# Start-up of the projection phase: retimed first loads and warm-up, and a one-pair look-ahead in the transposed-block evacuation on the Scalar and Vector engines

A Trainium2 kernel in raw Bass, reviewed for correctness before it was run.

## The reference

~~~python
import math
import jax, jax.numpy as jnp
from jax import lax
import numpy as np
D_MODEL = 1024
BATCH = 1
SEQ = 2048
DEPTH = 1
DEC_BATCH = 8
DEC_SEQ = 4
PAST_LEN = 2048
PAGE_SIZE = 128
W_GROUP = D_MODEL // 4
D_MIX = 4 * W_GROUP
N_HEADS = 4
HEAD_DIM = W_GROUP // N_HEADS
N_IN_COLS = 9 * W_GROUP
CONV_A = 4
CONV_B = 3
RGLRU_C = 8.0
POOL_WINDOWS = (2, 4, 8, 16)
POOL_BUF = max(POOL_WINDOWS) - 1
POOL_GROUP = W_GROUP // len(POOL_WINDOWS)
D_FF = 4 * D_MODEL
Q_BLOCK = 128
SB_BIAS_INIT = -7.0
ALPHA = (2.0 * DEPTH) ** 0.25
BETA = (8.0 * DEPTH) ** -0.25
LN_EPS = 1e-5
kernel_name = "hybrid_parallel_heads_decode_step"
def layer_norm(x, g, b):
    xf = x.astype(jnp.float32)
    mu = jnp.mean(xf, -1, keepdims=True)
    var = jnp.mean(jnp.square(xf - mu), -1, keepdims=True)
    return ((xf - mu) * lax.rsqrt(var + LN_EPS) * g + b).astype(x.dtype)
def causal_conv(u, buf, w):
    width = w.shape[0]
    T = u.shape[1]
    ext = jnp.concatenate([buf.astype(u.dtype), u], axis=1)
    y = sum(w[j] * ext[:, j:j + T] for j in range(width))
    return y, ext[:, -(width - 1):]
def rglru(xc, h0, wa, ba, wx, bx, lam):
    B, T, _ = xc.shape
    xh = xc.reshape(B, T, N_HEADS, HEAD_DIM)
    r = jax.nn.sigmoid(jnp.einsum('bthi,hij->bthj', xh, wa).reshape(B, T, W_GROUP) + ba)
    i = jax.nn.sigmoid(jnp.einsum('bthi,hij->bthj', xh, wx).reshape(B, T, W_GROUP) + bx)
    log_a = -RGLRU_C * r.astype(jnp.float32) * jax.nn.softplus(-lam.astype(jnp.float32))
    a = jnp.exp(log_a)
    b = jnp.sqrt(-jnp.expm1(2.0 * log_a)) * (i * xc).astype(jnp.float32)
    def combine(c1, c2):
        a1, b1 = c1
        a2, b2 = c2
        return a1 * a2, a2 * b1 + b2
    a_cum, b_cum = lax.associative_scan(combine, (a, b), axis=1)
    h = a_cum * h0.astype(jnp.float32)[:, None, :] + b_cum
    return h.astype(xc.dtype), h[:, -1].astype(xc.dtype)
def pool_mixer(p, buf, p0, w_pool, scale):
    B, T, _ = p.shape
    ext = jnp.concatenate([buf.astype(p.dtype), p], axis=1)
    extf = ext.astype(jnp.float32)
    cs = jnp.concatenate([jnp.zeros_like(extf[:, :1]), jnp.cumsum(extf, axis=1)], axis=1)
    upper = cs[:, POOL_BUF + 1:]
    pos = p0 + jnp.arange(T)
    outs = []
    for g, w in enumerate(POOL_WINDOWS):
        sl = slice(g * POOL_GROUP, (g + 1) * POOL_GROUP)
        lower = cs[:, POOL_BUF + 1 - w:POOL_BUF + 1 - w + T, sl]
        cnt = jnp.minimum(w, pos + 1).astype(jnp.float32)[None, :, None]
        outs.append((upper[..., sl] - lower) / cnt)
    pooled = jnp.concatenate(outs, axis=-1)
    d = (pooled - p.astype(jnp.float32)).astype(p.dtype).reshape(B, T, len(POOL_WINDOWS), POOL_GROUP)
    y = jnp.einsum('btgi,gij->btgj', d, w_pool).reshape(B, T, W_GROUP) * scale
    return y, ext[:, -POOL_BUF:]
def sb_block(q, k, v, q_start, sb_bias):
    Tq, Tk = q.shape[1], k.shape[1]
    z = jnp.einsum('bqhd,bkhd->bhqk', q.astype(jnp.float32), k.astype(jnp.float32)) * (HEAD_DIM ** -0.5)
    z = z + sb_bias.astype(jnp.float32)[None, :, None, None]
    qpos = q_start + jnp.arange(Tq)
    kpos = jnp.arange(Tk)
    mask = kpos[None, :] < qpos[:, None]
    l = jnp.where(mask, jax.nn.log_sigmoid(-z), 0.0)
    later = jnp.flip(jnp.cumsum(jnp.flip(l, -1), -1), -1) - l
    w = jnp.where(mask, jnp.exp(jax.nn.log_sigmoid(z) + later), 0.0)
    return jnp.einsum('bhqk,bkhd->bqhd', w, v.astype(jnp.float32)).astype(q.dtype)
def stick_breaking(q, k_all, v_all, p0, sb_bias):
    T = q.shape[1]
    outs = []
    for qs in range(0, T, Q_BLOCK):
        qe = min(T, qs + Q_BLOCK)
        outs.append(sb_block(q[:, qs:qe], k_all[:, :p0 + qe], v_all[:, :p0 + qe], p0 + qs, sb_bias))
    return jnp.concatenate(outs, axis=1)
def mixer_layer(x, past_k, past_v, h0, buf_a, buf_b, buf_p, p0,
                w_in, conv_a_w, conv_a_b, lru_wa, lru_ba, lru_wx, lru_bx, lru_lambda,
                conv_b_w, sb_bias, pool_w, pool_scale, w_out):
    B, T, _ = x.shape
    proj = x @ w_in
    xa, ga, xb, gb, gc, q, k, v, xp = jnp.split(proj, 9, axis=-1)
    xc, new_buf_a = causal_conv(xa, buf_a, conv_a_w)
    xc = xc + conv_a_b
    ha, new_h = rglru(xc, h0, lru_wa, lru_ba, lru_wx, lru_bx, lru_lambda)
    ya = ha * jax.nn.gelu(ga)
    uc, new_buf_b = causal_conv(gc * xb, buf_b, conv_b_w)
    yb = gb * uc
    qh = q.reshape(B, T, N_HEADS, HEAD_DIM)
    kh = k.reshape(B, T, N_HEADS, HEAD_DIM)
    vh = v.reshape(B, T, N_HEADS, HEAD_DIM)
    if past_k is None:
        k_all, v_all = kh, vh
    else:
        k_all = jnp.concatenate([past_k.astype(kh.dtype), kh], axis=1)
        v_all = jnp.concatenate([past_v.astype(vh.dtype), vh], axis=1)
    yc = stick_breaking(qh, k_all, v_all, p0, sb_bias).reshape(B, T, W_GROUP)
    yd, new_buf_p = pool_mixer(xp, buf_p, p0, pool_w, pool_scale)
    out = jnp.concatenate([ya, yb, yc, yd], axis=-1) @ w_out
    return out, (kh, vh, new_h, new_buf_a, new_buf_b, new_buf_p)
def sq_relu_mlp(x, w1, w2):
    return jnp.square(jax.nn.relu(x @ w1)) @ w2
def trunk(x, p0, cache_k, cache_v, page_table, states, weights):
    (ln_in_g, ln_in_b, w_in, conv_a_w, conv_a_b, lru_wa, lru_ba, lru_wx, lru_bx, lru_lambda,
     conv_b_w, sb_bias, pool_w, pool_scale, w_out, ln1_g, ln1_b, w_ff1, w_ff2, ln2_g, ln2_b) = weights
    h_s, a_s, b_s, p_s = states
    x = layer_norm(x, ln_in_g, ln_in_b)
    new = []
    for l in range(DEPTH):
        if page_table is None:
            pk = pv = None
        else:
            nb, npg = page_table.shape
            pk = cache_k[l][page_table].reshape(nb, npg * PAGE_SIZE, N_HEADS, HEAD_DIM)
            pv = cache_v[l][page_table].reshape(nb, npg * PAGE_SIZE, N_HEADS, HEAD_DIM)
        mix, st = mixer_layer(x, pk, pv, h_s[l], a_s[l], b_s[l], p_s[l], p0,
                              w_in[l], conv_a_w[l], conv_a_b[l], lru_wa[l], lru_ba[l], lru_wx[l],
                              lru_bx[l], lru_lambda[l], conv_b_w[l], sb_bias[l], pool_w[l], pool_scale[l],
                              w_out[l])
        x = layer_norm(ALPHA * x + mix, ln1_g[l], ln1_b[l])
        x = layer_norm(ALPHA * x + sq_relu_mlp(x, w_ff1[l], w_ff2[l]), ln2_g[l], ln2_b[l])
        new.append(st)
    stacked = [jnp.stack([s[j] for s in new]) for j in range(6)]
    return x, stacked
def setup_inputs(seed: int = 0) -> dict:
    key = jax.random.key(seed)
    ks = iter(jax.random.split(key, 48))
    def nrm(shape, s):
        return jax.random.normal(next(ks), shape, jnp.float32) * s
    n_pages = PAST_LEN // PAGE_SIZE
    n_pool = (DEC_BATCH * n_pages * 5) // 4
    page_table = jax.random.permutation(next(ks), n_pool)[:DEC_BATCH * n_pages]
    page_table = page_table.reshape(DEC_BATCH, n_pages).astype(jnp.int32)
    u = jax.random.uniform(next(ks), (DEPTH, W_GROUP), jnp.float32, 0.9, 0.999)
    lru_lambda = jnp.log(u) - jnp.log1p(-u)
    return {
        "x_prompt": nrm((BATCH, SEQ, D_MODEL), 1.0),
        "x_sample": nrm((DEC_BATCH, DEC_SEQ, D_MODEL), 1.0),
        "cache_k": nrm((DEPTH, n_pool, PAGE_SIZE, N_HEADS, HEAD_DIM), 1.0),
        "cache_v": nrm((DEPTH, n_pool, PAGE_SIZE, N_HEADS, HEAD_DIM), 1.0),
        "state_rglru_h": nrm((DEPTH, DEC_BATCH, W_GROUP), 0.5),
        "state_conv_a": nrm((DEPTH, DEC_BATCH, CONV_A - 1, W_GROUP), 1.0),
        "state_conv_b": nrm((DEPTH, DEC_BATCH, CONV_B - 1, W_GROUP), 1.0),
        "state_pool": nrm((DEPTH, DEC_BATCH, POOL_BUF, W_GROUP), 1.0),
        "page_table": page_table,
        "ln_in_g": 1.0 + nrm((D_MODEL,), 0.02),
        "ln_in_b": nrm((D_MODEL,), 0.02),
        "w_in": nrm((DEPTH, D_MODEL, N_IN_COLS), D_MODEL ** -0.5),
        "conv_a_w": nrm((DEPTH, CONV_A, W_GROUP), CONV_A ** -0.5),
        "conv_a_b": nrm((DEPTH, W_GROUP), 0.01),
        "lru_wa": nrm((DEPTH, N_HEADS, HEAD_DIM, HEAD_DIM), HEAD_DIM ** -0.5),
        "lru_ba": nrm((DEPTH, W_GROUP), 0.01),
        "lru_wx": nrm((DEPTH, N_HEADS, HEAD_DIM, HEAD_DIM), HEAD_DIM ** -0.5),
        "lru_bx": nrm((DEPTH, W_GROUP), 0.01),
        "lru_lambda": lru_lambda,
        "conv_b_w": nrm((DEPTH, CONV_B, W_GROUP), CONV_B ** -0.5),
        "sb_bias": SB_BIAS_INIT + nrm((DEPTH, N_HEADS), 0.1),
        "pool_w": nrm((DEPTH, len(POOL_WINDOWS), POOL_GROUP, POOL_GROUP), POOL_GROUP ** -0.5),
        "pool_scale": 1.0 + nrm((DEPTH, W_GROUP), 0.02),
        "w_out": nrm((DEPTH, D_MIX, D_MODEL), BETA * D_MIX ** -0.5),
        "ln1_g": 1.0 + nrm((DEPTH, D_MODEL), 0.02),
        "ln1_b": nrm((DEPTH, D_MODEL), 0.02),
        "w_ff1": nrm((DEPTH, D_MODEL, D_FF), BETA * D_MODEL ** -0.5),
        "w_ff2": nrm((DEPTH, D_FF, D_MODEL), BETA * D_FF ** -0.5),
        "ln2_g": 1.0 + nrm((DEPTH, D_MODEL), 0.02),
        "ln2_b": nrm((DEPTH, D_MODEL), 0.02),
    }
def reference(x_prompt, x_sample, cache_k, cache_v, state_rglru_h, state_conv_a, state_conv_b, state_pool,
              page_table, ln_in_g, ln_in_b, w_in, conv_a_w, conv_a_b, lru_wa, lru_ba, lru_wx, lru_bx,
              lru_lambda, conv_b_w, sb_bias, pool_w, pool_scale, w_out, ln1_g, ln1_b, w_ff1, w_ff2, ln2_g, ln2_b):
    weights = (ln_in_g, ln_in_b, w_in, conv_a_w, conv_a_b, lru_wa, lru_ba, lru_wx, lru_bx, lru_lambda,
               conv_b_w, sb_bias, pool_w, pool_scale, w_out, ln1_g, ln1_b, w_ff1, w_ff2, ln2_g, ln2_b)
    B = x_prompt.shape[0]
    dt = x_prompt.dtype
    prompt_states = (jnp.zeros((DEPTH, B, W_GROUP), dt),
                     jnp.zeros((DEPTH, B, CONV_A - 1, W_GROUP), dt),
                     jnp.zeros((DEPTH, B, CONV_B - 1, W_GROUP), dt),
                     jnp.zeros((DEPTH, B, POOL_BUF, W_GROUP), dt))
    y_prompt, sp = trunk(x_prompt, 0, None, None, None, prompt_states, weights)
    sample_states = (state_rglru_h, state_conv_a, state_conv_b, state_pool)
    past_len = page_table.shape[1] * PAGE_SIZE
    y_sample, ss = trunk(x_sample, past_len, cache_k, cache_v, page_table, sample_states, weights)
    return (y_prompt, y_sample, sp[0], sp[1], ss[0], ss[1], sp[2], ss[2], sp[3], ss[3], sp[4], ss[4], sp[5], ss[5])
_drawn_inputs = setup_inputs
def setup_inputs(seed=0):
    import zlib
    import numpy as np
    out = dict(_drawn_inputs(seed))
    spreads = {}
    factors = {'cache_k': 6.439,
     'cache_v': 5.132,
     'lru_ba': 22.691,
     'lru_bx': 8.0,
     'sb_bias': 8.0,
     'pool_scale': 27.862,
     'ln1_g': 7.765,
     'ln1_b': 7.541,
     'ln2_g': 7.448,
     'ln2_b': 7.98}
    for name, (base, spread) in spreads.items():
        noise = np.random.default_rng([zlib.crc32(name.encode()), seed]).standard_normal(out[name].shape)
        drawn = base * np.exp(spread * noise) if base else spread * noise
        out[name] = __import__('jax').numpy.asarray(drawn.astype(out[name].dtype))
    for name, factor in factors.items():
        out[name] = (out[name] * factor).astype(out[name].dtype)
    return out
~~~

## The kernel before

This version passed the check below.

Parts that the change does not touch are left out, as marked.

~~~python
from contextlib import ExitStack, contextmanager
import numpy as np
import concourse.bass as bass
from concourse import mybir
F32 = mybir.dt.float32
F32R = mybir.dt.float32r
I32 = mybir.dt.int32
ACT = mybir.ActivationFunctionType
ALU = mybir.AluOpType
P = 128
D = 1024
KT = D // P
SEQ = 2048
DECB, DECT = 8, 4
SMP = DECB * DECT
TOK = SEQ + SMP
BLK = 416
NB = TOK // BLK
ROW = 104
NR = BLK // ROW
NC_IN = 18
FT = 32
HF = FT // 2
NN = 8
D1 = 4
PRO = KT + NN
SA_, SB_ = 0, HF - NN
SC_ = SB_ + HF
SD_ = SC_ + HF
SE_ = SD_ + D1
SD2 = SE_ + KT
SN_ = SD2 + HF - D1
STEPS = SN_ + NN
LAST = STEPS - KT - NN
TOTAL = PRO + (NB - 1) * STEPS + LAST
HD = 64
NH = 4
PAGE = 128
NPG = 16
PAST = NPG * PAGE
RING = 4
QT = SEQ // P
AHEAD = 2
ZB = 3
CHW = 512
ALPHA = 2.0 ** 0.25
LINES = 256
HALF = KT // 2 * P
ODD = 2 * HALF + BLK * 4 % LINES // 4
WT = ODD + 2 * HALF
X_AT = 0
W_AT = (0, 64, 192)
EPS = 1e-5
RC = 8.0
BUFA, BUFB, BUFP = 3, 2, 15
WINDOWS = (2, 4, 8, 16)
XA, GA, XB, GB, GC, Q, K, V, XP = range(9)
ORDER = [(g, c) for g in (XA, GA, XB, GC, GB, XP, K, V, Q) for c in (0, 1)]
AT = {gc: n for n, gc in enumerate(ORDER)}
K0 = AT[K, 0]
PCW, PCB, PBA, PBX, PLAM, PBW, PSC, PINV, NPV = 0, 4, 5, 6, 7, 8, 11, 12, 13
SO_H, SO_A, SO_B, SO_P = 0, 1 + DECB, 1 + DECB + BUFA * (1 + DECB), 1 + DECB + (BUFA + BUFB) * (1 + DECB)
SO_N = (1 + DECB) * (1 + BUFA + BUFB + BUFP)
ROW_PARTS = ((0, 96), (96, ROW))
GROUPS = [(a, min(a + P, BLK)) for a in range(0, BLK, P)]
NATB = NR * NB
XFB = NB * KT // 2
CONST_ALL = 16 * 18
# ... lines 69 to 109 left out
STEPS_B = FT + FT + KT
PRE = KT + 2
N_STEPS = PRE + NB * STEPS_B - KT
CH = SEQ // CHW
SETS = [(c, h, a) for c in range(CH) for h in range(NH) for a in range(c, -1, -1)]
N_SETS, N_UNITS = len(SETS), 4 * len(SETS)
FIRST = [SETS.index((c, h, c)) for c in range(CH) for h in range(NH)]
FINAL = [SETS.index((c, h, 0)) for c in range(CH) for h in range(NH)]
ALONE = 20
SLOTS = N_UNITS + 4
SHARE = (50, 50, SLOTS - ALONE - 100)
SLOT_AT = {}
# ... lines 122 to 125 left out
STAT_AT = {base_of(b) + r: (b + 1, which) for b in range(NB - 1) for which, r in enumerate((65, 67))}
KORD = (0, 1, 2, 3, 6, 7, 4, 5)
NEED = (4, 8, 12, 16, 16)
GRP = 4
FIN = NC_IN - GRP
P_STEPS = [(p, b) for b in range(NB) for p in range(GRP)]
P_STEPS += [(p, b) for p in range(GRP, FIN) for b in range(NB)]
P_STEPS += [(p, b) for b in range(NB) for p in range(FIN, NC_IN) if b < NB - 1 or p < NC_IN - 2]
N_P = len(P_STEPS)
P_AT = {pb: j for j, pb in enumerate(P_STEPS)}
FIN_AT = P_AT[FIN, 0]
STG = 4
STORES = [16 * len(range(u, N_P, STG)) for u in range(STG)]
PORD = [(XA, 0), (GA, 0), (XA, 1), (GA, 1), (XB, 0), (GC, 0), (GB, 0), (XP, 0), (XB, 1), (GC, 1), (GB, 1), (XP, 1)] + [
    (g, c) for g in (K, Q, V) for c in (0, 1)]
P_OF = {gc: p for p, gc in enumerate(PORD)}
A_AT = {21 + 3 * n: n for n in range(2 * NB)}
B_AT = {j: n for n, j in enumerate((37, 40, 43, 46, 49, 55, 57, 59, 61, 63))}
D_AT = {j: n for n, j in enumerate((50, 52, 54, 56, 58, 60, 62, 64, 66, 68))}
SPLIT = {16: 4, 17: 5, 24: 6, 29: 7, 34: 8, 39: 9, 44: 10, 49: 11, 54: 12, 59: 13, 64: 14, 66: 15, 67: 16, 69: 17, 84: 18, 86: 19}
SLOT_OF = {14: 0, 15: 3, 16: 2, 17: 1, 18: 2, 19: 0}
FREED = {4: 0, 5: 1, 14: 12, 15: 3, 16: 2, 17: 13, 18: 16, 19: 14}
A_IN = [16 * (2 * (n // 2 + 1) + 2 * len([m for m in range(n % 2, n + 1, 2) if m % NB == NB - 1])) for n in range(2 * NB)]
B_IN = [16 * (3 * (n + 1) + (n + 1) // NB) for n in range(2 * NB)]
D_IN = [16 * (n // 2 + 1 + 2 * len([m for m in range(n % 2, n + 1, 2) if m % NB == NB - 1])) for n in range(2 * NB)]
LASTW = SEQ - (NB - 1) * BLK
SUNITS = 2 * 4 * DECB
K_AT, V_AT = 10, 33
# ... lines 154 to 162 left out
V_AT_STEP = {78: 0, 81: 1, 83: 2}
V_AT_SLOT = {24: 3, 40: 4, 60: 5, 80: 6, 110: 7}
# ... lines 165 to 168 left out
TOPS = [t for t in range(N_UNITS) if SETS[t // 4][0] == SETS[t // 4][2]]
# ... lines 170 to 177 left out
def build(nc, x_all, w_all, pvec, lnp, rows2, gates_a, gates_x, poolw, sbh, sbr, masks, ident_d, ck, cv, ptab,
          st_h, st_a, st_b, st_p, y_out, kv_out, so_out):
    ctx = ExitStack()
    with ctx:
        def sb(name, shape, dt=F32, stack=ctx):
            return stack.enter_context(nc.sbuf_tensor(name, shape, dt))
# ... lines 184 to 188 left out
        def sem(name):
            return ctx.enter_context(nc.semaphore(name))
        proj_d = nc.dram_tensor("proj_scratch", (NC_IN, P, TOK), F32, kind="Internal").ap()
        x1_d = nc.dram_tensor("x1_scratch", (KT, P, TOK), F32, kind="Internal").ap()
        vt_d = nc.dram_tensor("v_scratch", (CH, 2, P, 2, 4 * P), F32, kind="Internal").ap()
        y_d = nc.dram_tensor("mixed_scratch", (KT, P, TOK), F32, kind="Internal").ap()
        PS = ctx.enter_context(nc.psum_tensor("PS", [P, 8, 512], F32))
# ... lines 196 to 241 left out
        with ExitStack() as e1:
# ... lines 243 to 245 left out
            xf2 = sb("x_full_2", [P, 4, BLK], F32, e1)
        def x_hi(b):
            return xearly[:, b, 0, :, :] if b < 2 else xlate[:, b - 2, 0, :, :]
        def x_lo(b):
            return xearly[:, b, 1, :, :] if b < 2 else xlate[:, b - 2, 1, :, :]
        def x_full(b, k, n=1):
            t = xf2 if b < NB - 1 and k >= 4 else xf
            return t[:, k % 4:k % 4 + n, :] if n > 1 else t[:, k % 4, :]
# ... lines 254 to 400 left out
        s_lve, s_lsd, s_lny, s_xfin = sem("ln_eps_added"), sem("ln_root_made"), sem("ln_scaled"), sem("x_residual_made")
        def place_free(eng, other, b, k):
            i = k // 2
            if b == NB - 1 and k < 2:
# ... lines 405 to 447 left out
        def _(sp):
            n_const = [0]
            def const(dst, src):
                sp.dma_start(dst, src).then_inc(s_const, 16)
                n_const[0] += 16
            def load_raw(p):
                if p in (2, 3):
                    spare = x23[:, 1, p - 2, :, :].rearrange("p k t -> p (k t)")
                    sp.dma_start(spare[:, 0:KT * P], w_all[AT[PORD[p]]]).then_inc(s_raw2[p - 2], 16)
                    return
                if p >= 4:
                    sp.wait_ge(s_wl, p - 3 if p < 6 else p - 1)
                sp.dma_start(raw[:, p % 2, :], w_all[AT[PORD[p]] if p < NC_IN else p]).then_inc(s_raw[p % 2], 16)
            def load_rows(b):
                if b >= 2:
                    sp.wait_ge(s_bt, (b - 1) * KT)
                for j, (first, last) in enumerate(GROUPS):
                    sp.dma_start(x_rows(b)[0:last - first, j, :], x_all[b * BLK + first:b * BLK + last]).then_inc(
                        s_xin[b % 2] if b else s_xr0[j], 16)
            def store_x1(b, k):
                sp.wait_ge(s_xfa, b * 4 + k // 2 + 1)
                sp.wait_ge(s_xfd, b * 4 + k // 2 + 1)
                sp.dma_start(x1_d[k:k + 2, :, b * BLK:(b + 1) * BLK].rearrange("k p t -> p k t"), x_full(b, k, 2)).then_inc(s_t1st[k // 2], 16)
            def store_stage(j):
                p, b = P_STEPS[j]
                g, c = PORD[p]
                dst = kv_out[2 * (g == V) + c] if g in (K, V) else proj_d[AT[g, c]]
                sp.wait_ge(s_ev1, j + 1)
                sp.dma_start(dst[:, b * BLK:(b + 1) * BLK], stage[:, j % STG, :]).then_inc(s_stg[j % STG], 16)
            load_rows(0)
            const(ident[:, :], ident_d)
            const(ln_gb[:, :, :], lnp)
            load_raw(0)
            load_raw(1)
            load_rows(1)
            load_raw(2)
            load_raw(3)
            for k in range(0, KT, 2):
                store_x1(0, k)
            load_rows(2)
            const(pv[:, :, :], pvec)
            const(mask[:, :], masks)
            const(bias_h[:, 0:NH], sbh)
            const(bias_h[:, NH:NH + 1], sbr)
            load_raw(4)
            for b in range(NB - 1):
                if b:
                    store_stage(b * GRP - 1)
                store_stage(b * GRP)
                if b == 0:
                    load_raw(5)
                store_stage(b * GRP + 1)
                if b == 0:
                    store_stage(b * GRP + 2)
                store_x1(b + 1, 0)
                store_x1(b + 1, 2)
                if b:
                    store_stage(b * GRP + 2)
# ... lines 506 to 581 left out
            def load_y(b):
                if b == 1:
                    sp.wait_ge(s_bt, NB * KT + KT)
                if b > 1:
                    sp.wait_ge(s_out, 16 * NR * (b - 1))
# ... lines 587 to 684 left out
        def _(pe):
            def turn_back(b, k):
# ... lines 687 to 689 left out
                if k >= 4 or b:
                    pe.wait_ge(s_xfd if k % 2 else s_xfa, b * 4 + (k - 4) // 2 + 1)
                for j, (first, last) in enumerate(GROUPS):
                    n = last - first
                    ins = pe.transpose(PS[:, 4 + k % 4, first:last], x_rows(b)[0:n, j, k * P:(k + 1) * P], ident[0:n, 0:n])
                ins.then_inc(s_bt, 1)
            def project(j, amid=(), turned=()):
                p, b = P_STEPS[j]
# ... lines 698 to 701 left out
                for k in range(KT):
                    if p == 0:
                        pe.wait_ge(s_xl, b * KT + k + 1)
                    if k == KT // 2:
                        if j in V_AT_STEP:
                            turn_v(V_AT_STEP[j])
                        for tau in amid:
                            attention(tau)
                        for d in turned:
                            turn_back(1, d)
                    w_h, w_l = w_at(wp_hi(p), k), w_at(wp_lo(p), k)
                    pe.matmul(out, w_h, x_hi(b)[:, k, :], start=(k == 0), stop=False)
                    pe.matmul(out, w_h, x_lo(b)[:, k, :], start=False, stop=False)
                    ins = pe.matmul(out, w_l, x_hi(b)[:, k, :], start=False, stop=(k == KT - 1))
                ins.then_inc(s_pst, 1)
            def project_two():
                for k in range(KT):
                    pe.wait_ge(s_xl, k + 1)
                    for p in range(2):
                        if k == 0:
                            pe.wait_ge(s_wh, p + 1)
                        out, w_h = PS[:, p, 0:BLK], w_at(wp_hi(p), k)
                        pe.matmul(out, w_h, x_hi(0)[:, k, :], start=(k == 0), stop=False)
                        pe.matmul(out, w_h, x_lo(0)[:, k, :], start=False, stop=False)
                for p in range(2):
                    pe.wait_ge(s_wl, p + 1)
                    for k in range(KT):
                        ins = pe.matmul(PS[:, p, 0:BLK], w_at(wp_lo(p), k), x_hi(0)[:, k, :], start=False, stop=(k == KT - 1))
                    ins.then_inc(s_pst, 1)
            pe.wait_ge(s_zero, 1)
            pe.wait_ge(s_xr0[2], 16)
            for _ in range(4):
                pe.matmul(PS[:, 7, 0:BLK], x23[:, 0, 0, 0, 0:P], x23[:, 0, 0, 0, :], start=True, stop=True)
            pe.wait_ge(s_const, 32)
            for k in range(KT):
                turn_back(0, k)
            project_two()
            for b in range(NB):
                for p in range(GRP):
                    if 0 < b < NB - 1 and p >= 2:
                        for k in range(4 * p - 8, 4 * p - 4):
                            turn_back(b + 1, k)
                    if b or p >= 2:
                        project(b * GRP + p, turned=range(4) if b == 0 and p == 3 else ())
                    if b == 0 and p == 3:
                        for k in range(4, KT):
                            turn_back(1, k)
            def a_gates(n):
                pe.wait_ge(s_axc, n + 1)
                for what in (0, 1):
                    if n:
                        pe.wait_ge(s_agev, 2 * n - 1 + what)
                    pe.matmul(PS[:, 6 + what, 0:BLK], gsel[:, n // NB, what, :], axc[:, n % 2, :], start=True, stop=True).then_inc(s_agp, 1)
            def d_product(n):
                pe.wait_ge(s_dmean, n + 1)
                if n:
                    pe.wait_ge(s_dev, n)
                pe.matmul(PS[:, 5, 0:BLK], gsel[:, n // NB, 2, :], d5[:, :], start=True, stop=True).then_inc(s_dgp, 1)
# ... lines 760 to 911 left out
            def dense(n, groups=range(KT)):
# ... lines 913 to 924 left out
                for g in groups:
# ... lines 926 to 935 left out
                    if i == 0:
                        if kind == "down":
                            pe.wait_ge(s_hl, b * FT + q * KT + k + 1)
                        elif kind == "up" and q == 0:
                            pe.wait_ge(s_xl, (NB + b) * KT + k + 1)
                        elif kind == "out" and g % 2 == 0:
                            pe.wait_ge(s_yl, b * 4 + g // 2 + 1)
# ... lines 943 to 979 left out
            def second_half(src, done, js=range(NR)):
                for j in js:
# ... lines 982 to 984 left out
                    ins.then_inc(s_ft, 1)
            def norm1_back(ks):
                for k in ks:
                    if k < 4:
                        pe.wait_ge(s_natd, NR)
                        pe.wait_ge(s_nat, NATB + k + 1)
                    else:
                        pe.wait_ge(s_xfd if k % 2 else s_xfa, XFB + (k - 4) // 2 + 1)
                    for j in range(NR):
                        ins = pe.transpose(PS[:, 4 + k % 4, j * ROW:(j + 1) * ROW], nat3[0:ROW, j, k * P:(k + 1) * P],
                                           ident[0:ROW, 0:ROW])
                    ins.then_inc(s_bt, 1)
            def norm1_stat(b, which):
                pe.wait_ge(s_llo, 2 * (b - 1) + which + 1)
# ... lines 999 to 1050 left out
            last_tiles(1)
            pe.wait_ge(s_hev, 6)
            second_half(acc, NR, (2, 3))
        @block.scalar
        def _(act):
            own = Tally(act, s_act)
            def split_hi(p):
                if p in (2, 3):
                    act.wait_ge(s_raw2[p - 2], 16)
                else:
                    act.wait_ge(s_raw[p % 2], 16 * max(p // 2, 1))
                if p >= 4:
                    act.wait_ge(s_pst, last_p_step(freed_by(p)) + 1)
                if p == FIN + 1:
                    act.wait_ge(s_mst[0], 16 * 2 * NB)
                act.activation(halves(wp_hi(p)), raw_in_halves(p), ACT.Copy).then_inc(s_wh, 1)
            def norm(src, dst, j, col):
                act.activation(dst, src, ACT.Identity, bias=nmr[0:ROW, col:col + 1], scale=rstd[0:ROW, col:col + 1]).then_inc(s_nat, 1)
            def block_std(b):
                act.wait_ge(s_ve, b + 1)
                act.activation(std[:, :], var[:, :], ACT.Sqrt).then_inc(s_std, 1)
            def block_norm(b):
                act.wait_ge(s_nmr, b + 1)
                for j, width in ((0, D), (2, D // 2)):
                    row = x_rows(b)[:, j, 0:width]
                    act.activation(row, row, ACT.Identity, bias=nmr[:, j:j + 1], scale=rstd[:, j:j + 1]).then_inc(s_nat, 2)
            def block_back(b, ks):
                for k in ks:
                    if k % 2 == 0 and (b or k):
                        act.wait_ge(s_bt, b * KT + k + 1)
                        place_free(act, s_xl, b, k)
                        act.activation(x_full(b, k), PS[:, 4 + k % 4, 0:BLK], ACT.Identity, bias=ln_gb[:, 1, k:k + 1],
                                       scale=ln_gb[:, 0, k:k + 1]).then_inc(s_xfa, 1)
                    elif k % 2:
                        wait_apart(act, s_xfa, b * 4 + k // 2 + 1)
                        act.wait_ge(s_xfd, b * 4 + k // 2 + 1)
                        act.activation(x_hi(b)[:, k - 1:k + 1, :], x_full(b, k - 1, 2), ACT.Copy).then_inc(s_xh, 2)
            def put_out(j):
                act.wait_ge(s_pst, j + 1)
                if j >= STG:
                    act.wait_ge(s_stg[j % STG], 16 * (j // STG))
                act.activation(stage[:, j % STG, :], PS[:, j % 3, 0:BLK], ACT.Copy).then_inc(s_ev1, 1)
            act.wait_ge(s_mzero, 1)
            act.activation(std[0:ROW, :], gsel[0:ROW, 0, 0, 0:NR], ACT.Sqrt).then_inc(s_root, 1)
            wait_apart(act, s_root, 1)
            block_std(0)
            block_norm(0)
            split_hi(0)
            split_hi(1)
            act.wait_ge(s_const, 32)
            block_back(0, range(KT))
            split_hi(2)
            split_hi(3)
            put_out(0)
            put_out(1)
            block_std(1)
            block_norm(1)
            put_out(2)
            block_back(1, range(KT))
            for b in range(1, NB - 1):
                j = b * GRP
                put_out(j - 1)
                put_out(j)
                block_std(b + 1)
# ... lines 1115 to 1134 left out
            def d_act(n):
                act.wait_ge(s_dgp, n + 1)
                if n:
                    act.wait_ge(s_mst[2], 16 * n)
                act.activation(d6[:, :], PS[:, 5, 0:BLK], ACT.Copy, bias=0.0, scale=pv[:, n // NB, PSC:PSC + 1]).then_inc(s_dev, 1)
            def round_q(w):
                act.wait_ge(s_qin, 32 * (w + 1))
                if w >= 2:
                    act.wait_ge(s_z, 4 * FIRST[w - 1])
                act.activation(qs[:, w % 2, :], qst[:, :], ACT.Copy).then_inc(s_qhi, 1)
            def round_k(v):
                act.wait_ge(s_kin2, 32 * (v + 1))
                if v >= 2:
                    act.wait_ge(s_z, 4 * (v - 1))
                act.activation(khl[:, v % 2, 0, :], kst[:, :], ACT.Copy).then_inc(s_khi, 1)
            def round_v(m):
                act.wait_ge(s_vtr, m + 1)
                act.activation(vmk[:, :, :, 0:HD], PS[:, 4, :].rearrange("p (j h d) -> p h j d", h=2, d=HD), ACT.Copy).then_inc(s_vhi, 1)
            def sigmoids(t):
                v, i, w, top = unit(t)
# ... lines 1155 to 1165 left out
            def round_w(t):
# ... lines 1167 to 1171 left out
                act.activation(wth[:, 0:nj, i * P:(i + 1) * P], PS[:, 5 + 2 * (t % 2), 0:w].rearrange("p (j q) -> p j q", q=P),
                               ACT.Copy).then_inc(s_wth, 1)
            def low_part(w):
                act.wait_ge(s_av, FINAL[w] + 1)
                if w:
                    act.wait_ge(s_yc, w)
                act.activation(ytm[:, :], PS[HD:P, 3, :], ACT.Copy).then_inc(s_ylow, 1)
            def attention(tau):
                if 2 <= tau < N_UNITS + 2:
# ... lines 1181 to 1191 left out
            def hi_ahead(n):
# ... lines 1193 to 1196 left out
                act.wait_ge(s_raw[n % 2], 16 * (NC_IN // 2 + n // 2))
                act.activation(halves(w_hi(n)), raw_halves(n), ACT.Copy).then_inc(s_wh, 1)
            def hidden(n):
                kind, b, q, i = step_at(n)
# ... lines 1201 to 1209 left out
                wait_apart(act, s_hf, f + 1)
                act.activation(hh[:, i, :], hf[:, f % 2, :], ACT.Copy).then_inc(s_hh, 1)
            def late_out(i):
                act.wait_ge(s_step, KT + i + 1)
                act.activation(stage[:, i, :], PS[:, (N_P + KT + i) % 3, 0:BLK], ACT.Copy).then_inc(s_lev, 1)
            def split_y(b, g):
                k = KORD[2 * g]
                act.wait_ge(s_yin2 if k == 4 else s_yin, 16 * (b + 1) if k == 4 else 32 * (b + 1))
                if b:
                    if g < 3:
                        act.wait_ge(s_afree, (b - 1) * 3 + g + 1)
                    else:
                        act.wait_ge(s_step, base_of(b - 1) + 56)
                act.activation(ah[:, k:k + 2, :], yin[:, k:k + 2, :], ACT.Copy).then_inc(s_yh, 1)
            def row_std(e):
                j = e % NR
                act.wait_ge(s_ve, NB + e + 1)
                act.activation(std[0:ROW, j:j + 1], var[0:ROW, j:j + 1], ACT.Sqrt).then_inc(s_std, 1)
            def half_copies(done):
                for j in range(NR):
                    act.wait_ge(s_fh, done + j + 1)
                    act.activation(nat3[0:ROW, j, 0:512], PS[0:ROW, 4 + j, :], ACT.Copy).then_inc(s_fc, 1)
            def half_norms(e, n1):
                act.wait_ge(s_ve, NB + e + NR)
# ... lines 1234 to 1241 left out
            def norm1_hi(b, which):
                act.wait_ge(s_spr if which else s_sum, b)
                act.activation(lhl[:, 0, :], lspr[:, :] if which else lsum[:, :], ACT.Copy).then_inc(s_lhi, 1)
            def norm1_root(b):
                act.wait_ge(s_lve, b)
                act.activation(lrs[:, :], lrs[:, :], ACT.Sqrt).then_inc(s_lsd, 1)
            def norm1_x_hi(b, ks):
                for k in ks:
                    act.wait_ge(s_lny, (b - 1) * KT + k + 1)
                    act.activation(ah[:, k, :], xr[:, k, :], ACT.Identity, bias=ln_gb[:, 3, k:k + 1]).then_inc(s_xh, 1)
            def norm1_x_whole(b, ks):
                for k in ks:
                    act.wait_ge(s_xl, (NB + b) * KT + k + 1)
                    act.activation(xr[:, k, :], xr[:, k, :], ACT.Identity, bias=ln_gb[:, 3, k:k + 1]).then_inc(s_xfin, 1)
            def norm1_back(ks):
                for k in ks:
                    if k % 2 == 0:
                        act.wait_ge(s_bt, NB * KT + k + 1)
                        act.activation(xr[:, k, :], PS[:, 4 + k % 4, 0:BLK], ACT.Identity, bias=ln_gb[:, 3, k:k + 1],
                                       scale=ln_gb[:, 2, k:k + 1]).then_inc(s_xfa, 1)
                        wait_apart(act, s_xfa, XFB + k // 2 + 1)
                    else:
                        act.wait_ge(s_xfd, XFB + k // 2 + 1)
                    act.activation(ah[:, k, :], xr[:, k, :], ACT.Copy).then_inc(s_xh, 1)
            def norm2_std(b, j):
                row_std(NR * (b + 1) + j)
            def z_low(e):
# ... lines 1269 to 1276 left out
                at_ = half * SMP if e < 2 else 0
                act.activation(zlow[HD * half:HD * half + HD, 0:w], PS[HD - HD * half:P - HD * half, 3, at_:at_ + w], ACT.Copy).then_inc(s_zlow, 1)
            def sample_sigmoids(c):
                act.wait_ge(s_zadd, 2 if c < 0 else 4 + 2 * c)
# ... lines 1281 to 1284 left out
            def pages_hi(u):
# ... lines 1286 to 1291 left out
                if u >= 2:
                    act.wait_ge(s_used, u - 1)
                act.activation(ghl[:, u % 2, 0, :], src, ACT.Copy).then_inc(s_ghi, 1)
            def sample_w_hi(k):
                act.wait_ge(s_wsT, k + 1)
# ... lines 1297 to 1299 left out
                act.activation(wsp[:, t:t + 4, :, 0:16], PS[:, 4 + 2 * (k % 2), :].rearrange("p (j b r) -> p j b r", b=DECB, r=16),
                               ACT.Copy).then_inc(s_wsh, 1)
            def sample_rows(b):
                act.wait_ge(s_vac, b + 1)
                act.activation(yrow[32 * (b % 4):32 * (b % 4) + 32, b // 4, :], PS[0:32, 3 + 3 * (b % 2), 0:2 * P], ACT.Copy).then_inc(s_yrow, 1)
            def sample(r):
                if r == K_AT - 1:
                    act.wait_ge(s_vnt, 1)
                    act.activation(vnw[:, 0, :], PS[0:SMP, 4, 0:2 * P], ACT.Copy).then_inc(s_vnh, 1)
                    z_low(0)
                    z_low(1)
# ... lines 1311 to 1404 left out
        def _(dve):
            own = Tally(dve, s_dve)
            def split_lo(p):
                dve.wait_ge(s_wh, p + 1)
                dve.tensor_tensor(halves(wp_lo(p)), raw_in_halves(p), halves(wp_hi(p)).bitcast(F32), ALU.subtract).then_inc(s_wl, 1)
            def size(j):
                return GROUPS[j][1] - GROUPS[j][0]
            def block_var(b):
                if b:
                    dve.wait_ge(s_xin[b % 2], 16 * NR * (b // 2 + b % 2))
                for j in range(NR):
                    if b == 0:
                        dve.wait_ge(s_xr0[j], 16)
                    for h in range(2):
                        ins = dve.bn_stats(bn[0:size(j), j, h, :], x_rows(b)[0:size(j), j, h * 512:(h + 1) * 512])
                own.up(ins)
                own.sync()
                if b:
                    dve.wait_ge(s_nmr, b)
                for j in range(NR):
                    ins = dve.bn_aggr(mv[0:size(j), j, :], bn[0:size(j), j, :, :])
                own.up(ins)
                own.sync()
                if b:
                    dve.wait_ge(s_std, b)
                dve.tensor_scalar(var[:, :], mv[:, :, 1], EPS, None, ALU.add).then_inc(s_ve, 1)
            def block_nmr(b):
                dve.wait_ge(s_std, b + 1)
                if b:
                    dve.wait_ge(s_nat, NR * b)
                own.up(dve.reciprocal(rstd[:, :], std[:, :]))
                own.sync()
                dve.scalar_tensor_tensor(out=nmr[:, :], in0=mv[:, :, 0], scalar=-1.0, in1=rstd[:, :], op0=ALU.mult,
                                         op1=ALU.mult).then_inc(s_nmr, 1)
                dve.wait_ge(s_nmr, b + 1)
                for j, start in ((1, 0), (2, D // 2), (3, 0)):
                    row = x_rows(b)[0:size(j), j, start:D]
                    dve.tensor_scalar(row, row, rstd[0:size(j), j:j + 1], nmr[0:size(j), j:j + 1], ALU.mult,
                                      ALU.add).then_inc(s_natv, 1)
            def block_back(b, ks):
                for k in ks:
                    if k % 2:
                        if b == 0 and k == 1:
                            dve.wait_ge(s_bt, 1)
                            dve.tensor_scalar(x_full(0, 0), PS[:, 4, 0:BLK], ln_gb[:, 0, 0:1], ln_gb[:, 1, 0:1], ALU.mult,
                                              ALU.add).then_inc(s_xfa, 1)
                        dve.wait_ge(s_bt, b * KT + k + 1)
                        place_free(dve, s_xh, b, k)
                        dve.tensor_scalar(x_full(b, k), PS[:, 4 + k % 4, 0:BLK], ln_gb[:, 0, k:k + 1], ln_gb[:, 1, k:k + 1],
                                          ALU.mult, ALU.add).then_inc(s_xfd, 1)
                        dve.wait_ge(s_xh, b * KT + k + 1)
                        dve.tensor_tensor(x_lo(b)[:, k - 1:k + 1, :], x_full(b, k - 1, 2), x_hi(b)[:, k - 1:k + 1, :].bitcast(F32),
                                          ALU.subtract).then_inc(s_xl, 2)
            dve.memset(gsel[:, :, :, :], 0.0).then_inc(s_mzero, 1)
            dve.memset(x23[:, 0, 0, 0, :], 0.0).then_inc(s_zero, 1)
            own.up(dve.memset(mv[:, :, :], 1.0))
            block_var(0)
            block_nmr(0)
            dve.wait_ge(s_const, 32)
            block_back(0, range(KT))
            for p in range(3):
                split_lo(p)
            block_var(1)
            split_lo(3)
            block_nmr(1)
            for b in range(NB - 1):
                if b:
                    block_nmr(b + 1)
                block_back(b + 1, range(KT))
                if b + 2 < NB:
                    block_var(b + 2)
            def op(ins):
                own.up(ins)
                own.sync()
            split_lo(4)
            split_lo(5)
            dve.wait_ge(s_const, CONST_ALL)
            for m in s_t1st:
                dve.wait_ge(m, 16 * NB)
            op(dve.tensor_scalar(nbias_h[:, :], bias_h[:, :], -1.0, None, ALU.mult))
# ... lines 1485 to 1487 left out
            L = lambda n: lam[:, :, n]
# ... lines 1489 to 1619 left out
            def round_q(w):
                dve.wait_ge(s_qhi, w + 1)
                dve.tensor_tensor(qs[HD:P, w % 2, :], qst[HD:P, :], qs[HD:P, w % 2, :].bitcast(F32), ALU.subtract).then_inc(s_qlo, 1)
            def round_k(v):
                dve.wait_ge(s_khi, v + 1)
                dve.tensor_tensor(khl[:, v % 2, 1, :], kst[:, :], khl[:, v % 2, 0, :].bitcast(F32), ALU.subtract).then_inc(s_klo, 1)
            def round_v(m):
                dve.wait_ge(s_vhi, m + 1)
                dve.tensor_tensor(vmk[:, :, :, HD:P], PS[:, 4, :].rearrange("p (j h d) -> p h j d", h=2, d=HD),
                                  vmk[:, :, :, 0:HD].bitcast(F32), ALU.subtract).then_inc(s_vlo, 1)
            def scan(t):
                v, i, w, top = unit(t)
# ... lines 1632 to 1642 left out
            def round_w(t):
# ... lines 1644 to 1646 left out
                dve.tensor_tensor(wtl[:, 0:nj, i * P:(i + 1) * P], PS[:, 5 + 2 * (t % 2), 0:w].rearrange("p (j q) -> p j q", q=P),
                                  wth[:, 0:nj, i * P:(i + 1) * P].bitcast(F32), ALU.subtract).then_inc(s_wtl, 1)
            def head(w):
                dve.wait_ge(s_ylow, w + 1)
# ... lines 1651 to 1666 left out
            def lo_ahead(n):
                if n >= N_STEPS:
                    return
                dve.wait_ge(s_wh, n + (NC_IN + 1))
                dve.tensor_tensor(halves(w_lo(n)), raw_halves(n), halves(w_hi(n)).bitcast(F32), ALU.subtract).then_inc(s_wl, 1)
            def result(n):
                kind, b, q, o = step_at(n)
# ... lines 1674 to 1689 left out
            def hidden_lo(n):
                kind, b, q, i = step_at(n)
                f = b * FT + q * KT + i
                dve.wait_ge(s_hh, f + 1)
                dve.tensor_tensor(hl[:, i, :], hf[:, f % 2, :], hh[:, i, :].bitcast(F32), ALU.subtract).then_inc(s_hl, 1)
            def split_y(b, g):
                k = KORD[2 * g]
                dve.wait_ge(s_yh, b * 4 + g + 1)
                dve.tensor_tensor(al[:, k:k + 2, :], yin[:, k:k + 2, :], ah[:, k:k + 2, :].bitcast(F32), ALU.subtract).then_inc(s_yl, 1)
            def row_var(e):
                j = e % NR
# ... lines 1701 to 1792 left out
            def norm1_lo(b, which):
                dve.wait_ge(s_lhi, 2 * (b - 1) + which + 1)
                dve.tensor_tensor(lhl[:, 1, :], lspr[:, :] if which else lsum[:, :], lhl[:, 0, :].bitcast(F32),
                                  ALU.subtract).then_inc(s_llo, 1)
            def norm1_between(b):
                dve.wait_ge(s_stat, 2 * (b - 1) + 1)
                dve.scalar_tensor_tensor(out=ldev[:, :], in0=lsum[:, :], scalar=1.0 / KT, in1=PS[:, 4, 0:BLK], op0=ALU.mult,
                                         op1=ALU.subtract).then_inc(s_del, 1)
            def norm1_centre(b, ks):
                for k in ks:
                    own.up(dve.tensor_tensor(xr[:, k:k + 2, :], xr[:, k:k + 2, :],
# ... lines 1804 to 1807 left out
            def norm1_rstd(b):
                dve.wait_ge(s_lsd, b)
                op(dve.reciprocal(lrs[:, :], lrs[:, :]))
            def norm1_scale(b, ks):
                for k in ks:
                    dve.scalar_tensor_tensor(out=xr[:, k, :], in0=xr[:, k, :], scalar=ln_gb[:, 2, k:k + 1], in1=lrs[:, :],
                                             op0=ALU.mult, op1=ALU.mult).then_inc(s_lny, 1)
            def norm1_x_lo(b, ks):
                for k in ks:
                    dve.wait_ge(s_xh, (NB + b) * KT + k + 1)
                    dve.scalar_tensor_tensor(out=al[:, k, :], in0=xr[:, k, :], scalar=ln_gb[:, 3, k:k + 1],
                                             in1=ah[:, k, :].bitcast(F32), op0=ALU.add, op1=ALU.subtract).then_inc(s_xl, 1)
            def norm1_back(ks):
                for k in ks:
                    if k % 2:
                        dve.wait_ge(s_bt, NB * KT + k + 1)
                        dve.tensor_scalar(xr[:, k, :], PS[:, 4 + k % 4, 0:BLK], ln_gb[:, 2, k:k + 1], ln_gb[:, 3, k:k + 1],
                                          ALU.mult, ALU.add).then_inc(s_xfd, 1)
                for k in ks:
                    dve.wait_ge(s_xh, NB * KT + k + 1)
                    dve.tensor_tensor(al[:, k, :], xr[:, k, :], ah[:, k, :].bitcast(F32), ALU.subtract).then_inc(s_xl, 1)
            def norm2_row(b, j):
                e = NR * (b + 1) + j
# ... lines 1831 to 1840 left out
            def sample_new(part):
# ... lines 1842 to 1856 left out
                if part == 2:
                    for half in range(2):
                        for h in range(NH):
                            dve.tensor_tensor(window(half, h, 1), q_rows(half, h), window(half, h, 0).bitcast(F32), ALU.subtract).then_inc(s_qw, 1)
                    op(dve.tensor_copy(knw[:, 0, :, :], kqs[:, 2:4, :]))
                    dve.tensor_tensor(knw[:, 1, :, :], kqs[:, 2:4, :], knw[:, 0, :, :].bitcast(F32), ALU.subtract).then_inc(s_kn, 1)
# ... lines 1863 to 2124 left out
def kernel(**inputs):
# ... lines 2126 to 2146 left out
    arrays = {
# ... lines 2148 to 2151 left out
        "sbr": np.tile(np.repeat(f["sb_bias"][0], DECT), DECB)[:, None],
# ... lines 2153 to 2161 left out
    args = [nc.dram_tensor(k, a.shape, mybir.dt.from_np(a.dtype), kind="ExternalInput").ap() for k, a in arrays.items()]
    args += [nc.dram_tensor(k, s, F32, kind="ExternalOutput").ap() for k, s in outs.items()]
# ... lines 2164 to 2182 left out
~~~

## The change

The change shortens the start of the kernel. The constants are held back until the second group of block 0's rows has arrived, and the PE warm-up matmuls start at that same point. In `block_back`, each engine now evacuates the next pair's transposed tile from PSUM before it waits for the other engine to finish the current pair. The high and low splits of pair k thus overlap the evacuation of pair k+2, and the PE gets its banks back sooner.

~~~diff
--- before.py
+++ after.py
@@ -474,8 +474,9 @@
                 dst = kv_out[2 * (g == V) + c] if g in (K, V) else proj_d[AT[g, c]]
                 sp.wait_ge(s_ev1, j + 1)
                 sp.dma_start(dst[:, b * BLK:(b + 1) * BLK], stage[:, j % STG, :]).then_inc(s_stg[j % STG], 16)
             load_rows(0)
+            sp.wait_ge(s_xr0[1], 16)
             const(ident[:, :], ident_d)
             const(ln_gb[:, :, :], lnp)
             load_raw(0)
             load_raw(1)
@@ -728,9 +729,9 @@
                     for k in range(KT):
                         ins = pe.matmul(PS[:, p, 0:BLK], w_at(wp_lo(p), k), x_hi(0)[:, k, :], start=False, stop=(k == KT - 1))
                     ins.then_inc(s_pst, 1)
             pe.wait_ge(s_zero, 1)
-            pe.wait_ge(s_xr0[2], 16)
+            pe.wait_ge(s_xr0[1], 16)
             for _ in range(4):
                 pe.matmul(PS[:, 7, 0:BLK], x23[:, 0, 0, 0, 0:P], x23[:, 0, 0, 0, :], start=True, stop=True)
             pe.wait_ge(s_const, 32)
             for k in range(KT):
@@ -1074,18 +1075,21 @@
                 for j, width in ((0, D), (2, D // 2)):
                     row = x_rows(b)[:, j, 0:width]
                     act.activation(row, row, ACT.Identity, bias=nmr[:, j:j + 1], scale=rstd[:, j:j + 1]).then_inc(s_nat, 2)
             def block_back(b, ks):
-                for k in ks:
-                    if k % 2 == 0 and (b or k):
+                def whole(k):
+                    if b or k:
                         act.wait_ge(s_bt, b * KT + k + 1)
                         place_free(act, s_xl, b, k)
                         act.activation(x_full(b, k), PS[:, 4 + k % 4, 0:BLK], ACT.Identity, bias=ln_gb[:, 1, k:k + 1],
                                        scale=ln_gb[:, 0, k:k + 1]).then_inc(s_xfa, 1)
-                    elif k % 2:
-                        wait_apart(act, s_xfa, b * 4 + k // 2 + 1)
-                        act.wait_ge(s_xfd, b * 4 + k // 2 + 1)
-                        act.activation(x_hi(b)[:, k - 1:k + 1, :], x_full(b, k - 1, 2), ACT.Copy).then_inc(s_xh, 2)
+                whole(ks[0])
+                for k in ks[::2]:
+                    if k + 2 in ks:
+                        whole(k + 2)
+                    wait_apart(act, s_xfa, b * 4 + k // 2 + 1)
+                    act.wait_ge(s_xfd, b * 4 + k // 2 + 1)
+                    act.activation(x_hi(b)[:, k:k + 2, :], x_full(b, k, 2), ACT.Copy).then_inc(s_xh, 2)
             def put_out(j):
                 act.wait_ge(s_pst, j + 1)
                 if j >= STG:
                     act.wait_ge(s_stg[j % STG], 16 * (j // STG))
@@ -1441,21 +1445,24 @@
                     row = x_rows(b)[0:size(j), j, start:D]
                     dve.tensor_scalar(row, row, rstd[0:size(j), j:j + 1], nmr[0:size(j), j:j + 1], ALU.mult,
                                       ALU.add).then_inc(s_natv, 1)
             def block_back(b, ks):
-                for k in ks:
-                    if k % 2:
-                        if b == 0 and k == 1:
-                            dve.wait_ge(s_bt, 1)
-                            dve.tensor_scalar(x_full(0, 0), PS[:, 4, 0:BLK], ln_gb[:, 0, 0:1], ln_gb[:, 1, 0:1], ALU.mult,
-                                              ALU.add).then_inc(s_xfa, 1)
-                        dve.wait_ge(s_bt, b * KT + k + 1)
-                        place_free(dve, s_xh, b, k)
-                        dve.tensor_scalar(x_full(b, k), PS[:, 4 + k % 4, 0:BLK], ln_gb[:, 0, k:k + 1], ln_gb[:, 1, k:k + 1],
-                                          ALU.mult, ALU.add).then_inc(s_xfd, 1)
-                        dve.wait_ge(s_xh, b * KT + k + 1)
-                        dve.tensor_tensor(x_lo(b)[:, k - 1:k + 1, :], x_full(b, k - 1, 2), x_hi(b)[:, k - 1:k + 1, :].bitcast(F32),
-                                          ALU.subtract).then_inc(s_xl, 2)
+                def whole(k):
+                    if b == 0 and k == 1:
+                        dve.wait_ge(s_bt, 1)
+                        dve.tensor_scalar(x_full(0, 0), PS[:, 4, 0:BLK], ln_gb[:, 0, 0:1], ln_gb[:, 1, 0:1], ALU.mult,
+                                          ALU.add).then_inc(s_xfa, 1)
+                    dve.wait_ge(s_bt, b * KT + k + 1)
+                    place_free(dve, s_xh, b, k)
+                    dve.tensor_scalar(x_full(b, k), PS[:, 4 + k % 4, 0:BLK], ln_gb[:, 0, k:k + 1], ln_gb[:, 1, k:k + 1],
+                                      ALU.mult, ALU.add).then_inc(s_xfd, 1)
+                whole(ks[0] + 1)
+                for k in ks[::2]:
+                    if k + 2 in ks:
+                        whole(k + 3)
+                    dve.wait_ge(s_xh, b * KT + k + 2)
+                    dve.tensor_tensor(x_lo(b)[:, k:k + 2, :], x_full(b, k, 2), x_hi(b)[:, k:k + 2, :].bitcast(F32),
+                                      ALU.subtract).then_inc(s_xl, 2)
             dve.memset(gsel[:, :, :, :], 0.0).then_inc(s_mzero, 1)
             dve.memset(x23[:, 0, 0, 0, :], 0.0).then_inc(s_zero, 1)
             own.up(dve.memset(mv[:, :, :], 1.0))
             block_var(0)
~~~

## The check

The check is the build for the chip, then a run in the instruction-level simulator with its race detector on. The run must end, and the outputs must be finite and agree with the reference within bounds. The ways it can end:

A. it passes
B. a data race: two accesses to the same memory (SBUF, PSUM or DRAM) that nothing orders, a PSUM bank conflict among them
C. a semaphore race: a wait that different increments can meet, or an increment or clear that is not ordered with a wait and can change what the wait sees
D. deadlock or hang: instructions wait on each other for ever, whether the build finds the cycle, the simulator stops, or the run times out
E. NaN or inf turns up in an output or on the way
F. wrong values: finite, but they differ from the reference by more than the check allows
G. a read of memory that was never written or still holds another tile's data, or an access out of bounds
H. the build refuses the kernel: no space, an operand or instruction that the hardware rules do not allow, or a check of the builder such as low-precision accumulation
I. the chip stops the program with an error

## The review, before the run

**Retimed loads.** SP waits for `s_xr0[1]` after it has issued all of `load_rows(0)`, so it waits only on its own earlier DMA. `s_const` still reaches 32 from exactly the `ident` and `ln_gb` loads before anyone waits for 32. The later constants still come after the `store_x1(0, k)` calls. The PE warm-up reads only the zeroed `x23`, guarded by `s_zero`; `s_xr0` merely paced it. Bank 7 is rewritten later by the same engine. Safe.

**Indices.** For `range(KT)`, ACT runs whole(0), then whole(2) and hi(0,1), whole(4) and hi(2,3), whole(6) and hi(4,5), then hi(6,7). DVE runs whole(1), whole(3), lo(0,1), and so on. `s_xh` and `s_xl` still rise by 2 per pair. The DVE wait `b * KT + k + 2` with even k equals the old odd-k value. Subranges such as `range(4)` also work.

**Last block (b = 4).** `x_full` folds k and k+4 onto one slot of `xf`.
- ACT whole(4) needs lo(0,1) and the store of pair 0. lo(0,1) needs hi(0,1), already issued, and DVE whole(3).
- DVE whole(5) needs hi(0,1).
- ACT whole(6) needs lo(2,3), which needs hi(2,3) and DVE whole(5).

PE `turn_back(4, 4..7)` waits only for evacuations that are already issued. No cycle appears, though the body of `place_free` is only partly visible.

**`s_xfd` and `s_xfa` for b ≥ 1.** Each is incremented in order by one engine, so running one pair ahead keeps the meaning of every count.

**`s_xfa` for b = 0.** This place deserves the least trust, because two engines increment it. DVE evacuates k = 0: `dve.tensor_scalar(x_full(0, 0), PS[:, 4, 0:BLK], ...).then_inc(s_xfa, 1)`. ACT evacuates k = 2, 4 and 6.

In the old code ACT reached k = 1 first and ran `wait_apart(act, s_xfa, b * 4 + k // 2 + 1)`, that is `s_xfa >= 1`. Only then did it issue k = 2. DVE's increment was therefore always the first and ACT's the second.

In the new code whole(0) does nothing for b = 0. The loop then calls whole(2) before that wait. Its visible guard is `act.wait_ge(s_bt, b * KT + k + 1)`, which is `s_bt >= 3`. PE reaches 3 by `turn_back(0, 0..2)`, whose evacuation wait is skipped because `if k >= 4 or b:` is false. `place_free` should have nothing to wait for in block 0, since the place has no earlier occupant. So nothing orders ACT's increment after DVE's, and the value 1 can come from either.

Who relies on that value:
- PE `turn_back(0, 4)` waits for `s_xfa >= 1` alone before it overwrites bank 4. If ACT's k = 2 increment meets the wait, PE may write bank 4 while DVE still reads k = 0 there. The Trainium skill's page "PSUM — Partial Sum Buffer" describes such a same-bank overlap as a collision error.
- ACT's hi(0,1) and `store_x1(0, 0)` also wait for `s_xfa >= 1`. They wait for `s_xfd >= 1` as well, which follows x_full(0,0) in DVE order, so their data is covered.

DVE starts at `s_bt` 1 and ACT at 3, so the usual timing probably gives the right order. A detector that works from ordering should still report the wait as one that different increments can meet. The bank 4 data race is the same fault seen from the other side.

**Numerics and layout.** The operations and operands are the same; only their order changes. No new uninitialised read: every hi and lo still waits for both halves of its pair.

Chances: A 14%, B 10%, C 68%, D 4%, E 1%, F 1%, G 1%, H 1%, I 0%.

Forecast: C

## The result

The version failed with a semaphore race.

~~~text
SemaphoreRace: Activation (I-18836) increments semaphore 226:x_full_even_made from 1 to 2 and is not ordered after SP (I-68)'s wait for it >= 1, which can be met by DVE (I-24212) (incremented it to 1) and also by this update: on hardware the wait may pass after either.
~~~

## The repair

A later version passed the same check. Against the failing version:

~~~diff
--- before.py
+++ after.py
@@ -1071,42 +1071,44 @@
                 act.wait_ge(s_ve, b + 1)
                 act.activation(std[:, :], var[:, :], ACT.Sqrt).then_inc(s_std, 1)
             def block_norm(b):
                 act.wait_ge(s_nmr, b + 1)
                 for j, width in ((0, D), (2, D // 2)):
                     row = x_rows(b)[:, j, 0:width]
                     act.activation(row, row, ACT.Identity, bias=nmr[:, j:j + 1], scale=rstd[:, j:j + 1]).then_inc(s_nat, 2)
             def block_back(b, ks):
                 def whole(k):
-                    if b or k:
-                        act.wait_ge(s_bt, b * KT + k + 1)
-                        place_free(act, s_xl, b, k)
-                        act.activation(x_full(b, k), PS[:, 4 + k % 4, 0:BLK], ACT.Identity, bias=ln_gb[:, 1, k:k + 1],
-                                       scale=ln_gb[:, 0, k:k + 1]).then_inc(s_xfa, 1)
+                    act.wait_ge(s_bt, b * KT + k + 1)
+                    place_free(act, s_xl, b, k)
+                    if b == NB - 1 and k >= 4:
+                        act.wait_ge(s_xh, b * KT + k - 2)
+                    act.activation(x_full(b, k), PS[:, 4 + k % 4, 0:BLK], ACT.Identity, bias=ln_gb[:, 1, k:k + 1],
+                                   scale=ln_gb[:, 0, k:k + 1]).then_inc(s_xfa, 1)
                 whole(ks[0])
                 for k in ks[::2]:
                     if k + 2 in ks:
                         whole(k + 2)
                     wait_apart(act, s_xfa, b * 4 + k // 2 + 1)
                     act.wait_ge(s_xfd, b * 4 + k // 2 + 1)
                     act.activation(x_hi(b)[:, k:k + 2, :], x_full(b, k, 2), ACT.Copy).then_inc(s_xh, 2)
+                    if b == 0 and k == 0:
+                        split_hi(1)
             def put_out(j):
                 act.wait_ge(s_pst, j + 1)
                 if j >= STG:
                     act.wait_ge(s_stg[j % STG], 16 * (j // STG))
                 act.activation(stage[:, j % STG, :], PS[:, j % 3, 0:BLK], ACT.Copy).then_inc(s_ev1, 1)
             act.wait_ge(s_mzero, 1)
             act.activation(std[0:ROW, :], gsel[0:ROW, 0, 0, 0:NR], ACT.Sqrt).then_inc(s_root, 1)
             wait_apart(act, s_root, 1)
             block_std(0)
             block_norm(0)
             split_hi(0)
-            split_hi(1)
             act.wait_ge(s_const, 32)
             block_back(0, range(KT))
             split_hi(2)
             split_hi(3)
             put_out(0)
             put_out(1)
             block_std(1)
             block_norm(1)
             put_out(2)
@@ -1441,24 +1443,22 @@
                 dve.scalar_tensor_tensor(out=nmr[:, :], in0=mv[:, :, 0], scalar=-1.0, in1=rstd[:, :], op0=ALU.mult,
                                          op1=ALU.mult).then_inc(s_nmr, 1)
                 dve.wait_ge(s_nmr, b + 1)
                 for j, start in ((1, 0), (2, D // 2), (3, 0)):
                     row = x_rows(b)[0:size(j), j, start:D]
                     dve.tensor_scalar(row, row, rstd[0:size(j), j:j + 1], nmr[0:size(j), j:j + 1], ALU.mult,
                                       ALU.add).then_inc(s_natv, 1)
             def block_back(b, ks):
                 def whole(k):
-                    if b == 0 and k == 1:
-                        dve.wait_ge(s_bt, 1)
-                        dve.tensor_scalar(x_full(0, 0), PS[:, 4, 0:BLK], ln_gb[:, 0, 0:1], ln_gb[:, 1, 0:1], ALU.mult,
-                                          ALU.add).then_inc(s_xfa, 1)
                     dve.wait_ge(s_bt, b * KT + k + 1)
                     place_free(dve, s_xh, b, k)
+                    if b == NB - 1 and k >= 4:
+                        dve.wait_ge(s_xl, b * KT + k - 3)
                     dve.tensor_scalar(x_full(b, k), PS[:, 4 + k % 4, 0:BLK], ln_gb[:, 0, k:k + 1], ln_gb[:, 1, k:k + 1],
                                       ALU.mult, ALU.add).then_inc(s_xfd, 1)
                 whole(ks[0] + 1)
                 for k in ks[::2]:
                     if k + 2 in ks:
                         whole(k + 3)
                     dve.wait_ge(s_xh, b * KT + k + 2)
                     dve.tensor_tensor(x_lo(b)[:, k:k + 2, :], x_full(b, k, 2), x_hi(b)[:, k:k + 2, :].bitcast(F32),
                                       ALU.subtract).then_inc(s_xl, 2)
~~~

## Which parts matter

Each of these was run through the same check:

- only the part of the repair at lines 1080 to 1084 (from `if b or k:`) of the failing version: failed with a data race ("PsumBankConflict: PSUM bank conflict (core 0): Activation READ(PS) and the earlier DVE READ(PS) both use PSUM bank 4, partitions 0-31, and nothing orders them: the earlier instruction is DVE instruction #22 and engine Activation is only synchronized with DVE instructions through #21. Two engines may not access one 2048-byte PSUM bank within the same 32-partition quadrant at the same time, reads included and whether or not their bytes overlap (here partitions 0-127 on DVE and 0-127 on Activation): the bank is one single-ported RAM per partition and the ha")
- only the part of the repair at lines 1450 to 1456 (from `if b == 0 and k == 1:`) of the failing version: read memory that it had not written, or went out of bounds ("RuntimeError: Attempt to read data for sbuf tensor x_full (id: 36) accessed memory that's partially uninitialized")
- the repair without its part at lines 1080 to 1084 (from `if b or k:`) of the failing version: read memory that it had not written, or went out of bounds ("RuntimeError: Attempt to read data for sbuf tensor x_full (id: 36) accessed memory that's partially uninitialized")
- the repair without its part at lines 1092 to 1092 (from `def put_out(j):`) of the failing version: read memory that it had not written, or went out of bounds ("RuntimeError: Attempt to read data for sbuf tensor w_hi_lo_1 (id: 11) accessed memory that's uninitialized")
- the repair without its part at lines 1103 to 1103 (from `split_hi(1)`) of the failing version: failed with a data race ("RaceCondition: Single-core race (core 0) / READ(w_hi_lo_1) without proper synchronization with prior op WRITE(w_hi_lo_1) which is Activation instruction #10, but this READ is only synchronized with Activation instructions through #9. / Prior Instruction I-18844 : ACT Activation wait:S[raw_in1]>=16 out=[dt.float32r@w_hi_lo_1_set:[[2080, 128], [1056, 2], [1, 512]]] in=[dt.float32@w_raw_set+1024:[[2048, 128], [128, 2], [256, 4], [1, 128]], 0, 1, 0] func=ActivationFunctionType.Copy  update:S[w_hi_made]++1")
- the repair without its part at lines 1450 to 1456 (from `if b == 0 and k == 1:`) of the failing version: failed with a data race ("PsumBankConflict: PSUM bank conflict (core 0): Activation READ(PS) and the earlier DVE READ(PS) both use PSUM bank 4, partitions 0-31, and nothing orders them: the earlier instruction is DVE instruction #22 and engine Activation is only synchronized with DVE instructions through #21. Two engines may not access one 2048-byte PSUM bank within the same 32-partition quadrant at the same time, reads included and whether or not their bytes overlap (here partitions 0-127 on DVE and 0-127 on Activation): the bank is one single-ported RAM per partition and the ha")

## Why

**The fault.** `s_xfa` counts the even tiles of `x_full`, and in block 0 two engines increment it. DVE evacuates tile 0 with `dve.tensor_scalar(x_full(0, 0), PS[:, 4, 0:BLK], ...).then_inc(s_xfa, 1)`. ACT evacuates tiles 2, 4 and 6. Both lines existed before the change.

In the version that passed, ACT skipped k = 0, and at k = 1 it ran `wait_apart(act, s_xfa, b * 4 + k // 2 + 1)`, a wait for 1. Only after that did it evacuate k = 2. DVE's increment was therefore always 0 to 1 and ACT's first was always 1 to 2.

The change calls `whole(k + 2)` before that wait. For b = 0, `whole(0)` does nothing because of `if b or k:`. ACT's first work is then `whole(2)`, whose visible guard is `act.wait_ge(s_bt, b * KT + k + 1)`, that is `s_bt >= 3`. PE meets this without any evacuation. Neither increment is now ordered after the other, and either can take the count to 1.

**The message.** In the simulated run DVE did come first: "DVE (I-24212) (incremented it to 1)". ACT's increment "from 1 to 2" is then its k = 2 tile. SP's wait for 1 fits `sp.wait_ge(s_xfa, b * 4 + k // 2 + 1)` in `store_x1(0, 0)`, where the value is 0 + 0 + 1. That match is by reading; parts of the SP program are left out. By the same reading, PE's `turn_back(0, 4)` also waits for `s_xfa >= 1` and has the same fault, but the check stopped at SP.

**What removes it.** Two pieces work together:
- ACT's `whole` loses `if b or k:`, so ACT evacuates tile 0 itself.
- DVE's `if b == 0 and k == 1:` branch goes.

`s_xfa` in `block_back` then has one producer, which increments in program order, so every value names one tile. This is a cure, not a silencing: no check is weakened, and the look-ahead stays.

The runs show the two pieces are inseparable. With the ACT piece alone, or the repair without the DVE piece, both engines read bank 4 for tile 0 and the tool reports a PSUM bank conflict. With the DVE piece alone, or the repair without the ACT piece, nobody writes tile 0 and a read of `x_full` is partly uninitialised.

**What does not bear on it.** `split_hi(1)` is only moved, from before `block_back` to after the first high split. Adding it without deleting the old call gives a race on `w_hi_lo_1`; deleting without adding leaves that tile unwritten. Omitting both halves together was not run; by the code it does not touch `s_xfa`. The new waits on `s_xfa`-independent events in the start-up (`s_xr0[1]` on SP and on PE) remain in the passing version.

**Not settled.** The added waits `act.wait_ge(s_xh, b * KT + k - 2)` and `dve.wait_ge(s_xl, b * KT + k - 3)` apply only to the last block. For k = 4 and 5 they make each engine's own split of pair 0 complete before the same `xf` slots are overwritten. They cannot affect block 0. They lie in the same tested parts as the two pieces above, so no run shows whether the check would have demanded them. An alternative, restoring an `s_xfa >= 1` wait before `whole(2)` in block 0, is not run.

## On a chip

Harm is possible but takes unusual timing. By the code, the SP wait that was reported is also covered by its `s_xfd >= 1` wait, yet in the code shown PE's `turn_back(0, 4)` relies on `s_xfa >= 1` alone, so if ACT's k = 2 increment came first PE could write bank 4 while DVE still reads it. The Trainium skill's page "PSUM — Partial Sum Buffer" says such an overlap raises a collision error and can return wrong data; no chip run is shown, and in the simulated run DVE came first.

## The review in hindsight

The review forecast C and named the mechanism. The deciding step was to compare the old and new place of ACT's wait: "Only then did it issue k = 2", against a loop that "calls whole(2) before that wait". It then saw that `s_bt >= 3` does not order ACT after DVE, so "the value 1 can come from either".

It listed PE's `turn_back(0, 4)` first and `store_x1(0, 0)` among the others that rely on the value; the tool reported a wait by SP. It also judged rightly that usual timing gives the expected order while an order-based detector still objects.

One question was not asked. For DVE's whole(5) in the last block it named only "DVE whole(5) needs hi(0,1)", the other engine's read. It did not ask whether DVE's own lo(0,1), now immediately before whole(5), had finished reading the slot that whole(5) overwrites. The repair adds a wait exactly there, though no run shows that the check needed it.

## What to carry to other kernels

When an instruction is hoisted above a wait, list everything that wait ordered, including which engine's increment comes first on a semaphore with more than one producer. A count of 1 names an event only if that event's increment is ordered before every other one; giving the semaphore a single producer engine made that true here. Moving a write from one engine to another must be done on both sides at once: one half alone gave a PSUM bank conflict, the other an uninitialised read.
